# A change to a kernel

A Trainium2 kernel in raw Bass. Each change is traced through the code before it is run; then its result is given, and at the end why.

## The inputs

From the reference program:

~~~python
D_MODEL = 1024
BATCH = 1
SEQ = 512
DEPTH = 2
ATT_WIDTH = D_MODEL // 2
ATT_HEADS = 8
HEAD_DIM = ATT_WIDTH // ATT_HEADS
Q_BLOCK = 128
GMLP_WIDTH = D_MODEL // 4
GMLP_GROUPS = 4
GMLP_GROUP_DIM = GMLP_WIDTH // GMLP_GROUPS
CHUNK = 128
CONV_WIDTH = D_MODEL // 4
CONV_GROUPS = 4
CONV_K = 3
MIX_WIDTH = ATT_WIDTH + GMLP_WIDTH + CONV_WIDTH
SPLIT_SIZES = (ATT_WIDTH, ATT_WIDTH, ATT_WIDTH, ATT_HEADS,
               GMLP_WIDTH, GMLP_WIDTH,
               CONV_WIDTH, CONV_WIDTH, CONV_WIDTH)
IN_COLS = sum(SPLIT_SIZES)
PEER_HEADS = 8
N_KEYS = 128
N_EXPERTS = N_KEYS * N_KEYS
PEER_TOPK = 16
D_KEY = 256
D_HALF = D_KEY // 2
PEER_CHUNK = 128
EPS = 1e-6
kernel_name = "hybrid_fox_gmlp_conv_peer"
_drawn_inputs = setup_inputs
def setup_inputs(seed: int = 0) -> dict:
    key = jax.random.key(seed)
    ks = jax.random.split(key, 16)
    f32 = jnp.float32
    nrm = lambda k, shp: jax.random.normal(k, shp, dtype=f32)
    return {
        "x": nrm(ks[0], (BATCH, SEQ, D_MODEL)),
        "norm1_g": 1.0 + 0.05 * nrm(ks[1], (DEPTH, D_MODEL)),
        "w_in": nrm(ks[2], (DEPTH, D_MODEL, IN_COLS)) * D_MODEL ** -0.5,
        "b_forget": 3.0 + 0.5 * nrm(ks[3], (DEPTH, ATT_HEADS)),
        "sgu_norm_g": 1.0 + 0.05 * nrm(ks[4], (DEPTH, GMLP_WIDTH)),
        "w_spatial": nrm(ks[5], (DEPTH, GMLP_GROUPS, CHUNK, CHUNK)) * CHUNK ** -0.5,
        "b_spatial": 1.0 + 0.1 * nrm(ks[6], (DEPTH, GMLP_GROUPS, CHUNK)),
        "conv_w": nrm(ks[7], (DEPTH, CONV_K, CONV_WIDTH)) * CONV_K ** -0.5,
        "mix_norm_g": 1.0 + 0.05 * nrm(ks[8], (DEPTH, MIX_WIDTH)),
        "w_out": nrm(ks[9], (DEPTH, MIX_WIDTH, D_MODEL)) * MIX_WIDTH ** -0.5,
        "norm2_g": 1.0 + 0.05 * nrm(ks[10], (DEPTH, D_MODEL)),
        "w_query": nrm(ks[11], (DEPTH, D_MODEL, PEER_HEADS * D_KEY)) * D_MODEL ** -0.5,
        "sub_keys": nrm(ks[12], (DEPTH, 2, N_KEYS, D_HALF)) * D_HALF ** -0.5,
        "expert_u": nrm(ks[13], (DEPTH, N_EXPERTS, D_MODEL)) * D_MODEL ** -0.5,
        "expert_v": nrm(ks[14], (DEPTH, N_EXPERTS, D_MODEL)) * PEER_HEADS ** -0.5,
        "final_g": 1.0 + 0.05 * nrm(ks[15], (D_MODEL,)),
    }
def setup_inputs(seed=0):
    import zlib
    import numpy as np
    out = dict(_drawn_inputs(seed))
    spreads = {}
    factors = {}
    for name, (base, spread) in spreads.items():
        noise = np.random.default_rng([zlib.crc32(name.encode()), seed]).standard_normal(out[name].shape)
        drawn = base * np.exp(spread * noise) if base else spread * noise
        out[name] = __import__('jax').numpy.asarray(drawn.astype(out[name].dtype))
    for name, factor in factors.items():
        out[name] = (out[name] * factor).astype(out[name].dtype)
    return out
~~~

## The kernel

This version passes the check below. Parts that the changes do not touch are left out, as marked.

~~~python
from contextlib import ExitStack
from itertools import accumulate, chain
import concourse.bass as bass
from concourse import mybir
ALU = mybir.AluOpType
ACT = mybir.ActivationFunctionType
AX = mybir.AxisListType
F32 = mybir.dt.float32
BF16 = mybir.dt.bfloat16
U32 = mybir.dt.uint32
P = 128
HALF = P // 2
# ... lines 13 to 16 left out
FOUR = 4
PAIR = 512
NBUF = 9
UNITBUF = 3
RING = 4
SIDE = 2
GROUP = 1
WARM_START, WARM_NORM = 12, 3
BODY = 9
ACT_LAG, DVE_LAG, POOL_LAG = 3, 3, 8
ADD_AT = 1
VEC_LAG = 2
NORM_STEPS = 12
GAP = 10
GATE_STEPS = 6
SECOND_HEAD, SECOND_CHUNK = (0, 2), (10, 3)
REST = 20
LEAST = 400
UNIT_LOAD = 1500
P_STEP, PV_STEP, OUT_STEP, AT_STEP, ATT_TAIL = 2, 4, 5, 6, 7
def trunk_kernel(nc, x_d, norm1_g, w_in, b_forget, sgu_g, w_spatial, b_spatial, conv_w, mix_g, w_out,
                 norm2_g, w_query, sub_keys, uv, final_g, out_d):
    L = norm1_g.shape[0]
    T, D = x_d.shape
# ... lines 41 to 46 left out
    GG = w_spatial.shape[2]
# ... lines 48 to 52 left out
    KEYS = sub_keys.shape[3]
    NE = uv.shape[0] // L
    PH = w_query.shape[3] // 2 // P
    UNITS = 2 * PH
    K = 16
    SLOTS = PH * K
    HC = 2
    CHUNKS = PH // HC
    CS = HC * K
    SCALE = float(DH) ** -0.5
# ... lines 63 to 67 left out
    passes = [(l, tiles) for l in range(L) for tiles in runs[min(l, 1)]]
    NP = len(passes)
    MT = max(len(tiles) for _, tiles in passes)
    first_seq = [sum(len(tiles) for _, tiles in passes[:p]) for p in range(NP + 1)]
# ... lines 72 to 76 left out
    for p in range(1, NP - 1):
        if len(inputs[p]) == 1 and passes[p - 1][0] == passes[p][0] == passes[p + 1][0]:
            inputs[p], inputs[p + 1] = inputs[p] + inputs[p + 1], []
    in_seq = [sum(map(len, inputs[:p])) for p in range(NP + 1)]
# ... lines 81 to 85 left out
    def in_count(p):
        return sum(len(tiles) > 0 for tiles in inputs[:p + 1])
    def input_follows(p):
        return any(inputs[q] and passes[q][0] == passes[p][0] for q in range(p + 1, NP))
# ... lines 90 to 100 left out
    query_units = [[("QY", c, half) for c in range(0, NQ, 2) for half in range(2)],
                   [("QY", c, quarter) for c in range(0, NQ, FOUR) for quarter in range(4)]]
    first_units = [u for name in ("V", "Q", "K", "G", "CC", "CI", "CB") for u in in_units if u[0] == name]
    units_of = [(in_units if p else first_units) * (len(inputs[p]) > 0) + other_units + query_units[min(p, 1)]
                for p in range(NP)]
    units = [(p, *key) for p in range(NP) for key in units_of[p]]
    n_first = len(units_of[0])
    first_home = [("slot", 0), ("slot", 1), ("slot", 2), ("slot", 4), ("slot", 5), ("slot", 6), ("slot", 7), ("slot", 8),
                  ("ring", 0), ("ring", 1), ("ring", 2), ("slot", 3)]
    def home_of(n):
        return first_home[n % len(first_home)] if n < n_first else ("ring", (n - n_first) % UNITBUF)
    homes = [home_of(n) for n in range(len(units))]
    nth_in_home = [homes[:n].count(homes[n]) for n in range(len(units))]
    def unit_before(n):
        same = [m for m in range(n) if homes[m] == homes[n]]
        return units[same[-1]] if same else None
    def last_in_slot(k):
        return units[max(m for m in range(n_first) if homes[m] == ("slot", k))]
# ... lines 119 to 132 left out
        order = []
# ... lines 134 to 148 left out
    def turns_gates(p):
        return [("GM",)] + [("CS",)] * (len(inputs[p]) > 0) + [("GT",)]
    turns_beside = turns_in(order_in(0)[1], len(inputs[0])) + turns_gates(0)
    def beside(p, attention, other):
# ... lines 153 to 159 left out
        assert next(attention, None) is None and next(other, None) is None
    def turns(p):
        nt, ni = len(passes[p][1]), len(inputs[p])
        order = [("T1", i, f) for i in range(ni) for f in range(2)] + [("ZF",)] * (ni > 0) + turns_in(order_in(p)[0], ni)
# ... lines 164 to 218 left out
    weights_of = [step_weights(p) for p in range(NP)]
# ... lines 220 to 222 left out
    def slots_of(p):
        return len(passes[p][1]) * SLOTS
    def first_slot(p):
        return first_seq[p] * SLOTS
    NSLOTS = first_slot(NP)
    def first_scores(p):
        nt = len(passes[p][1])
        return len(weights_of[p]) - FOUR * unit_steps(nt) - tail_steps(p) + 2 * unit_steps(nt)
# ... lines 231 to 239 left out
    def steps_done(n):
        rest = list(accumulate(weights_of[0][steps_ahead():]))
        total = steps_ahead() + sum(v * REST <= rest[-1] * min(n + 1, REST) for v in rest)
        for p in range(1, NP):
            a, b = pace(p)
            total += sum(v * (b - a) <= sums_of[p][-1] * min(max(n + 1 - a, 0), b - a) for v in sums_of[p])
        return total + max(n + 1 - first_slot(NP - 1), 0)
    def due(n):
        return steps_done(n) if n >= 0 else steps_ahead()
    def on_vector(n):
        wide_inputs = 40 <= n < 88
        return (n % 2 == 1 if wide_inputs else n % 4 == 3) and 8 <= n < SLOTS - 16
    def sums_by_tensor(n):
        return sum(not on_vector(m) for m in range(n))
    def sums_by_vector(n):
        return sum(on_vector(m) for m in range(n))
    def route_at(r):
        seq = r // CHUNKS
        if r <= 1:
            return SECOND_HEAD if r == 0 else SECOND_CHUNK
        if seq in first_seq and r % CHUNKS == 0:
            return CS * r - 18, 2
        p = pass_of[seq]
        c = r - first_seq[p] * CHUNKS
        return first_slot(p) + 27 * (c - 1) + (5 if p == 0 else 0), 1
    def route_parts(r):
        return 26 if r else 19
    def routes(n):
        return [r for r in range(NSLOTS // CS) if 0 <= n - route_at(r)[0] < -(-route_parts(r) // route_at(r)[1])]
    def exp_slot(r):
        a, n = route_at(r)
        return a + (15 if r else 8) // n + 1
    def gates_no(r):
        return r + 1
    def chunk_no(seq, c):
        return CHUNKS * seq + c
    ctx = ExitStack()
    with ctx:
        def sb(name, shape, dt=F32):
            return ctx.enter_context(nc.sbuf_tensor(name, shape, dt))
        def sem(name):
            return ctx.enter_context(nc.semaphore(name))
# ... lines 282 to 285 left out
        arena = sb("arena", [P, NBUF, 2 * D])
        diag = sb("diag", [P, NBUF, HALF])
        wring = [sb(f"unit{n}", [P, DC * COLS]) for n in range(UNITBUF)]
# ... lines 289 to 292 left out
        scores = sb("scores", [P, 2, UNITS, KEYS])
# ... lines 294 to 302 left out
        onehot = sb("onehot", [P, CS * K])
        small = sb("small", [P, 320])
        ident = sb("ident", [P, P])
        identc = sb("identc", [P, HALF])
# ... lines 307 to 312 left out
        g1 = sb("g1", [P, L, DC])
        bsp = sb("bsp", [P, L, GG])
        mixg = sb("mixg", [P, L, DC])
        cw = sb("cw", [P, L, 3, CC])
        bf = sb("bf", [H, L])
        ones = sb("ones", [P, 2])
        carry = sb("carry", [P, CC, 2])
        iota = sb("iota", [P, K])
        gate = sb("gate", [P, 2, SLOTS])
        eidx = sb("eidx", [P, 2, SLOTS], U32)
        dots = sb("dots", [P, BODY])
        gelu = sb("gelu", [P, BODY])
        wts = sb("wts", [P, BODY])
        stat = sb("stat", [P, 112])
        neghalf = sb("neghalf", [P, 16])
        def cut(region, at, shape):
            n = 1
            for s in shape:
                n *= s
            v = region[:, at:at + n]
            if len(shape) == 2:
                v = v.rearrange("p (a b) -> p a b", a=shape[0])
# ... lines 335 to 340 left out
        for p in range(NP):
# ... lines 342 to 349 left out
            else:
                vn[p], at = cut(rflat, 2 * FOUR * MT * P, [nt, GW])
# ... lines 352 to 356 left out
            if wide(p):
                q0 = first_seq[p]
                own = scores[:, q0 % 2, :, :].rearrange("p u k -> p (u k)")
# ... lines 360 to 364 left out
            elif not n:
                kept = h_nat[first_seq[p] % 3]
                g_in[p] = [kept[:, i * 2 * GW:(i + 1) * 2 * GW] for i in range(nt)]
        prob, probT = {}, {}
        for p in range(NP):
# ... lines 370 to 374 left out
        def gates(p):
            if len(g_in[p]) == 1:
                return g_in[p][0].unsqueeze(1)
            return (ug[:] if inputs[p] else h_nat[first_seq[p] % 3].rearrange("p (i n) -> p i n", i=MT))
        qy, _ = cut(rflat, 0, [FOUR, 2 * MT * P])
# ... lines 380 to 384 left out
        vals, at = cut(sflat, at, [2 * HC, K])
        kidx, at = cut(sflat, at, [2 * HC, K])
        top, at = cut(sflat, at, [HC, K])
        tidx, at = cut(sflat, at, [HC, K])
        tsel, at = cut(sflat, at, [CS])
        tself, at = cut(sflat, at, [CS])
        epart, at = cut(sflat, at, [2, CS])
        assert at <= 320
        kidx, tidx, tsel = kidx.bitcast(U32), tidx.bitcast(U32), tsel.bitcast(U32)
# ... lines 394 to 396 left out
        ss2, r2 = stat[:, 4:6], stat[:, 96:96 + L * TILES]
# ... lines 398 to 404 left out
        s_g1 = sem("norm1_gain_loaded")
        s_const = sem("const_loaded")
        s_layer = sem("layer_const_loaded")
        s_gain = sem("gain_loaded")
        s_setup = sem("setup_done")
        s_mask = sem("spatial_mask_done")
        s_unit = [sem(f"unit{n}_loaded") for n in range(UNITBUF)]
        s_early = [sem(f"unit_in_slot{n}_loaded") for n in range(NBUF)]
        s_wf = sem("forget_weights_loaded")
        s_half = sem("first_rows_multiplied")
        s_scored = sem("scores_in_psum")
        s_taken = sem("scores_taken")
        full = [sem(f"bank{n}_full") for n in range(RING + SIDE)]
        free = [sem(f"bank{n}_free") for n in range(RING + SIDE)]
# ... lines 419 to 432 left out
        s_nmax = sem("row_max_ready")
        s_pv = sem("head_out_in_psum")
        s_oh = sem("heads_out_ready")
        s_x = sem("x_mixed")
        s_sc = sem("exp_scores_ready")
        s_idx = sem("expert_numbers_ready")
        s_first = sem("first_expert_numbers_ready")
        s_gates = sem("gates_ready")
        s_gexp = sem("gate_logits_ready")
        s_land = [sem(f"slot_landed{n}") for n in range(NBUF)]
        s_dot = sem("dot_ready")
        s_ge = sem("expert_gelu_ready")
        s_wt = sem("expert_weight_ready")
        s_dg = sem("diag_ready")
# ... lines 447 to 469 left out
                eng.wait_ge(s_vsum, sums_by_vector(n + 1))
            else:
                eng.wait_ge(s_used, sums_by_tensor(n + 1))
        def unit_no(p, *key):
            return units.index((p, *key))
        def unit_rows(n):
            where, k = homes[n]
            return wring[k][:] if where == "ring" else arena[:, k, :]
        def unit_loaded(n):
            where, k = homes[n]
            return s_unit[k] if where == "ring" else s_early[k]
        def wait_unit_used(eng, p, name, f, half):
            if shares_banks(p, name, f, half):
                before = [u for u in units[:unit_no(p, name, f, half)] if shares_banks(*u)]
                eng.wait_ge(s_half, len(before) + 1)
                return
            if name == "O":
                key = ({3: "OC", 2: "OG", 1: "OA"}[f], N_OUT - 1)
            elif name == "QY" and p:
                key = (name, f + FOUR - 1)
            elif half is None:
# ... lines 491 to 494 left out
        def wait_unit(eng, p, *key):
# ... lines 496 to 499 left out
            if key[2] is None:
                return unit_rows(n).rearrange("p (c n) -> p c n", c=DC)
            return unit_rows(n).rearrange("p (c n) -> p c n", c=DC // 2)
        squares_before = [in_seq[p] + 3 * first_seq[p] for p in range(NP + 1)]
        roots_before = [3 * p + sum(len(tiles) > 0 for tiles in inputs[:p]) for p in range(NP + 1)]
# ... lines 505 to 509 left out
        def all_steps(dense, last_norms):
            for p in range(NP):
                yield from dense(p)
            yield from last_norms(NP - 1)
        def advance(work, n, count):
            for _ in range(n):
                if next(work, None) is None:
# ... lines 517 to 520 left out
        def _(sp):
            def load_unit(p, name, f, half):
                l, n = passes[p][0], unit_no(p, name, f, half)
                if unit_before(n):
                    wait_unit_used(sp, *unit_before(n))
# ... lines 526 to 531 left out
                width = D if name == "O" else COLS if half is None else PAIR
                rows = slice(0, DC) if half is None else slice(half * DC // 2, (half + 1) * DC // 2)
                if name == "O":
                    rows, f = slice(2 * f, 2 * f + 2), 0
                elif name == "QY" and p:
                    width, rows = FOUR * COLS, slice(2 * half, 2 * half + 2)
                sp.dma_start(unit_rows(n).rearrange("p (c n) -> p c n", n=width),
                             w[l, :, rows, o + f * COLS:o + f * COLS + width]).then_inc(unit_loaded(n), 16)
            def load_forget(p):
                if p:
                    wait_full(sp, made_by(p - 1), "ZF")
                sp.dma_start(wf[:], w_in[passes[p][0], :, :, O_F:O_F + H]).then_inc(s_wf, 16)
            def load_layer(p):
                l = passes[p][0]
                if p:
                    wait_full(sp, p - 1, "GM")
                    sp.wait_ge(s_scored, NQ * p)
                    sp.wait_ge(s_vn, p)
                sp.dma_start(wsp[:], w_spatial[l]).then_inc(s_layer, 16)
                sp.dma_start(sgu_b[:], sgu_g[l:l + 1, :].broadcast_to([P, GW])).then_inc(s_layer, 16)
                sp.dma_start(keysT[:], sub_keys[l]).then_inc(s_layer, 16)
            def load_gain(p):
                if p:
                    sp.wait_ge(s_h, 2 * first_seq[p])
                l = passes[p][0]
                sp.dma_start(gain[:], norm2_g[l:l + 1, :].broadcast_to([P, D])).then_inc(s_gain, 16)
            def load_x(t):
                sp.dma_start(x[:, t, :], x_d[t * P:(t + 1) * P, :]).then_inc(s_xin[t], 16)
            for t in passes[0][1]:
                load_x(t)
            for p in range(NP):
                if p and inputs[p]:
                    load_forget(p)
                for k, key in enumerate(units_of[p]):
                    load_unit(p, *key)
                    if p == 0 and k == 0:
                        sp.dma_start(g1[:], norm1_g.rearrange("l (c p) -> p l c", p=P),
                                     allow_slow_non_contiguous=True).then_inc(s_g1, 16)
                    if p == 0 and k == 1:
                        load_forget(0)
                        sp.dma_start(bf[:], b_forget.rearrange("l h -> h l"), allow_slow_non_contiguous=True).then_inc(s_const, 16)
                    if p == 0 and k == 4:
                        sp.dma_start(mixg[:], mix_g.rearrange("l p c -> p l c")).then_inc(s_const, 16)
                        sp.dma_start(bsp[:], b_spatial.rearrange("l p g -> p l g")).then_inc(s_const, 16)
                        sp.dma_start(cw[:], conv_w.rearrange("l p a c -> p l a c")).then_inc(s_const, 16)
                    if k == (UNITBUF - 1 if p else 5) and opens_layer(p):
                        load_layer(p)
                    if key == ("K", 0, 1) and opens_layer(p):
                        load_gain(p)
                    if p == 0 and key == ("O", 3, None):
                        for t in range(TILES):
                            if t not in passes[0][1]:
                                load_x(t)
            sp.wait_ge(s_h, 2 * first_seq[NP])
            sp.dma_start(gain[:], final_g.rearrange("(a d) -> a d", a=1).broadcast_to([P, D])).then_inc(s_gain, 16)
            for t in range(TILES):
                sp.wait_ge(s_out, t + 1)
                sp.dma_start(out_d[t * P:(t + 1) * P, :], fin[:, t % MT, :]).then_inc(s_st[t % MT], 16)
            for t in range(MT):
                sp.wait_ge(s_st[t], 16 * len(range(t, TILES, MT)))
        @block.gpsimd
        def _(pool):
            nc.gpsimd.memset(ident[:], 0.0).then_inc(s_setup, 1)
            nc.gpsimd.memset(causal[:], 0.0).then_inc(s_setup, 1)
            nc.gpsimd.memset(ones[:], 1.0).then_inc(s_setup, 1)
            nc.gpsimd.memset(neghalf[:], -0.5).then_inc(s_setup, 1)
            nc.gpsimd.iota(iota[:], pattern=[[1, K]], base=0, channel_multiplier=0,
                           allow_small_or_imprecise_dtypes=True).then_inc(s_setup, 1)
            pool.wait_ge(s_setup, 5)
            nc.gpsimd.affine_select(out=ident[:], in_=ident[:], compare_op=ALU.not_equal, fill=1.0, base=0,
                                    pattern=[[-1, P]], channel_multiplier=1).then_inc(s_setup, 1)
            nc.gpsimd.affine_select(out=causal[:], in_=causal[:], compare_op=ALU.is_ge, fill=MASKED,
                                    base=0, pattern=[[-1, P]], channel_multiplier=1).then_inc(s_setup, 1)
            pool.wait_ge(s_setup, 7)
            nc.gpsimd.tensor_copy(ident16[:], ident[:]).then_inc(s_setup, 1)
            for j in range(2):
                own = slice(j * HALF, (j + 1) * HALF)
# ... lines 609 to 619 left out
            def dense(p):
# ... lines 621 to 630 left out
                def input_products(names):
                    for name, f in names:
                        for e in range(unit_steps(ni)):
                            if (name, e) == ("CC", 1):
                                inverse_roots(gr[:, 0:nt * GG])
                                if opens_layer(p):
                                    pool.wait_ge(s_layer, 16 * 3 * (l + 1))
                                    nc.gpsimd.affine_select(out=wsp[:], in_=wsp[:], compare_op=ALU.is_ge, fill=0.0, base=0,
                                                            pattern=[[0, GG], [1, P]], channel_multiplier=-1).then_inc(s_mask, 1)
                            yield 1
                first, other = order_in(p)
                yield from input_products(first)
# ... lines 643 to 648 left out
                for f in range(N_OUT):
                    yield from idle(sum(out_steps(nt, name) for name in OUT_PARTS))
                yield from idle(NORM_STEPS + 2 * nt + 3)
                inverse_roots(r2[:, first_seq[p]:first_seq[p] + nt])
# ... lines 653 to 664 left out
            for n in range(NSLOTS):
                advance(work, due(n - POOL_LAG) - count[0], count)
                seq, j = n // SLOTS, n % SLOTS
                if j % CS == 0 and n:
                    pool.wait_ge(s_idx, HC * (chunk_no(seq, j // CS) + 1))
                elif n == 0:
                    pool.wait_ge(s_first, 1)
                elif n in (K // 2, K):
                    pool.wait_ge(s_idx, n // K + 1)
                if n >= NBUF:
                    wait_summed(pool, n - NBUF)
                else:
                    wait_unit_used(pool, *last_in_slot(n))
                pool.nop(nofuse=True)
                nc.gpsimd.indirect_dma_start(
                    arena[:, n % NBUF, :], None, uv,
                    bass.IndirectOffsetOnAxis(ap=eidx[:, seq % 2, j:j + 1], axis=0)).then_inc(s_land[n % NBUF], 16)
            advance(work, 10 ** 6, count)
            for t in passes[NP - 1][1]:
                advance(final(t), 10 ** 6, count)
        @block.scalar
        def _(act):
            steps = [0]
            def step(ins):
                steps[0] += 1
                ins.then_inc(s_act, 1)
                act.wait_ge(s_act, steps[0])
# ... lines 692 to 711 left out
            def dense(p):
                l, tiles = passes[p]
                nt, t0, q0 = len(tiles), tiles[0], first_seq[p]
                ni = len(inputs[p])
                N, M = nt * P, ni * P
                for i, t in enumerate(inputs[p]):
                    if l == 0:
                        act.wait_ge(s_xin[t], 16)
                    else:
                        act.wait_ge(s_xe, first_seq[0] + (l - 1) * TILES + t + 1)
# ... lines 722 to 730 left out
                first, other = order_in(p)
# ... lines 732 to 734 left out
                def input_products(names):
                    for name, f in names:
                        for e in range(unit_steps(ni)):
                            if (name, f, e) == (*first[0], 0):
# ... lines 739 to 743 left out
                            last = unit_steps(ni) - 1
# ... lines 745 to 810 left out
                            copy_out(probT[p][:, v % 2, 0:(tiles[v // H] + 1) * P], p, "P", v)
# ... lines 812 to 828 left out
                def take_scores(c):
                    act.wait_ge(s_scored, NQ * p + c + 1)
                    for i in range(nt):
                        seq = q0 + i
                        if c == 0 and seq >= 2:
                            act.wait_ge(s_idx, HC * (chunk_no(seq - 2, CHUNKS - 1) + 1))
# ... lines 835 to 852 left out
                last = 2 * unit_steps(nt) - 1
                for c in range(0, NQ, 2):
                    for e in range(last + 1):
# ... lines 856 to 861 left out
                        elif c and e >= last - 1:
                            k = c + e - last + 1
# ... lines 864 to 871 left out
            def final(t):
                act.wait_ge(s_xe, (L - 1) * TILES + t + 1)
# ... lines 874 to 883 left out
            for n in range(0, NSLOTS, GROUP):
                seq, j, b = n // SLOTS, n % SLOTS, n % BODY
                for g in range(GROUP):
                    advance(work, due(n + g - ACT_LAG) - count[0], count)
                    for r in routes(n + g):
                        if exp_slot(r) == n + g:
                            gate_exp(gates_no(r), r // CHUNKS, 0 if r else 1, HC)
# ... lines 891 to 894 left out
                elif j % CS == 0:
                    act.wait_ge(s_gates, gates_no(chunk_no(seq, j // CS)) + 1)
                group = slice(b, b + GROUP)
# ... lines 898 to 904 left out
                if on_vector(n):
                    continue
                act.wait_ge(s_wt, n + GROUP)
                if n >= NBUF:
                    wait_summed(act, n - NBUF)
                for g in range(GROUP):
                    nc.scalar.activation(diag[:, (n + g) % NBUF, :], identc[:], ACT.Copy,
                                         scale=wts[:, b + g:b + g + 1]).then_inc(s_dg, 1)
            advance(work, 10 ** 6, count)
            for t in passes[NP - 1][1]:
                advance(final(t), 10 ** 6, count)
        @block.vector
        def _(dve):
            V = nc.vector
            steps = [0]
            def step(ins):
                steps[0] += 1
                ins.then_inc(s_vec, 1)
                dve.wait_ge(s_vec, steps[0])
            step(V.memset(thirds[:], 0.0))
            step(V.memset(picks[:], 0.0))
            dve.wait_ge(s_setup, 8)
            for k in range(3):
                step(V.tensor_copy(picks[32 * k:32 * k + H, :], ident16[0:H, 0:H]))
            roots = [0]
            def mean_square(dst, src, width):
                return V.tensor_scalar(dst, src, 1.0 / width, EPS, ALU.mult, ALU.add)
            def ask_roots(ins):
# ... lines 933 to 938 left out
            def take_gates(seq, c, lo, hi, nth):
                dve.wait_ge(s_sc, nth + 1)
                step(V.tensor_reduce(dn[:, lo:hi], top[:, lo:hi, :], AX.X, ALU.add))
                step(V.reciprocal(dn[:, lo:hi], dn[:, lo:hi]))
                V.tensor_tensor(gate[:, seq % 2, c * CS + lo * K:c * CS + hi * K].rearrange("p (h k) -> p h k", h=hi - lo),
                                top[:, lo:hi, :], dn[:, lo:hi].unsqueeze(2).broadcast_to([P, hi - lo, K]),
                                ALU.mult).then_inc(s_gates, 1)
            def routing(l, seq, c):
                r = chunk_no(seq, c)
                lo = 0 if r else 1
                for k in range(lo, HC):
                    yield from topk_head(seq, c * HC + k, k)
                ask_exp(lo, HC)
                yield 1
                yield from expert_numbers(l, seq, c, lo, HC)
                take_gates(seq, c, lo, HC, gates_no(r))
            def first_head(l, seq):
                W = K // 2
                dve.wait_ge(s_taken, NQ * pass_of[seq] + 1)
                halves = [(scores[:, seq % 2, f, :], vals[:, f, :], kidx[:, f, :]) for f in range(2)]
# ... lines 959 to 963 left out
                step(V.tensor_tensor(s.rearrange("p (a b) -> p a b", a=W),
                                     vals[:, 0, 0:W].unsqueeze(2).broadcast_to([P, W, W]),
                                     vals[:, 1, 0:W].unsqueeze(1).broadcast_to([P, W, W]), ALU.add))
# ... lines 967 to 974 left out
                step(V.tensor_tensor(s.rearrange("p (a b) -> p a b", a=K),
                                     vals[:, 0, :].unsqueeze(2).broadcast_to([P, K, K]),
                                     vals[:, 1, :].unsqueeze(1).broadcast_to([P, K, K]), ALU.add))
# ... lines 978 to 980 left out
                eight_numbers(l, seq, W, K).then_inc(s_idx, 1)
                dve.wait_ge(s_idx, 1)
            def eight_numbers(l, seq, at, width):
# ... lines 984 to 986 left out
                for half in range(2):
# ... lines 988 to 992 left out
                    step(V.tensor_copy(epart[:, half, 0:width], kidx[:, half, 0:width]))
                    step(V.tensor_tensor(oh, iota[:, 0:width].unsqueeze(1).broadcast_to([P, W, width]),
                                         self.unsqueeze(2).broadcast_to([P, W, width]), ALU.is_equal))
                    step(V.tensor_tensor(oh, oh, epart[:, half, 0:width].unsqueeze(1).broadcast_to([P, W, width]), ALU.mult))
                    step(V.tensor_reduce(epart[:, half, K:K + W], oh, AX.X, ALU.add))
                number = epart[:, 0, K:K + W]
                step(V.scalar_tensor_tensor(out=number, in0=number, scalar=float(KEYS), in1=epart[:, 1, K:K + W],
                                            op0=ALU.mult, op1=ALU.add))
                step(V.tensor_scalar(number, number, float(l * NE), None, ALU.add))
                return V.tensor_copy(eidx[:, seq % 2, at:at + W], number)
            def topk_head(seq, h, k):
                dve.wait_ge(s_taken, NQ * pass_of[seq] + h + 1)
                for half in range(2):
                    s, v, n = scores[:, seq % 2, 2 * h + half, :], vals[:, 2 * k + half, :], kidx[:, 2 * k + half, :]
# ... lines 1007 to 1014 left out
                step(V.tensor_tensor(s.rearrange("p (a b) -> p a b", a=K),
                                     vals[:, 2 * k, :].unsqueeze(2).broadcast_to([P, K, K]),
                                     vals[:, 2 * k + 1, :].unsqueeze(1).broadcast_to([P, K, K]), ALU.add))
# ... lines 1018 to 1025 left out
            def expert_numbers(l, seq, c, lo, hi):
                n, k = hi - lo, slice(lo * K, hi * K)
# ... lines 1028 to 1030 left out
                for half in range(2):
                    if half == 0:
                        step(V.tensor_scalar(sel, places, 4, None, ALU.logical_shift_right))
# ... lines 1034 to 1037 left out
                    ep = epart[:, half, k]
# ... lines 1039 to 1041 left out
                    step(V.tensor_tensor(oh, iota[:].unsqueeze(1).broadcast_to([P, n * K, K]),
                                         self.unsqueeze(2).broadcast_to([P, n * K, K]), ALU.is_equal))
                    yield 1
                    step(V.tensor_tensor(oh4, oh4, ep3.unsqueeze(2).broadcast_to([P, n, K, K]), ALU.mult))
                    yield 1
                    step(V.tensor_reduce(ep, oh, AX.X, ALU.add))
                    yield 1
                step(V.scalar_tensor_tensor(out=epart[:, 0, k], in0=epart[:, 0, k], scalar=float(KEYS),
                                            in1=epart[:, 1, k], op0=ALU.mult, op1=ALU.add))
                step(V.tensor_scalar(epart[:, 0, k], epart[:, 0, k], float(l * NE), None, ALU.add))
                V.tensor_copy(eidx[:, seq % 2, c * CS + lo * K:c * CS + hi * K], epart[:, 0, k]).then_inc(s_idx, n)
                dve.wait_ge(s_idx, HC * chunk_no(seq, c) + hi)
            def dense(p):
                l, tiles = passes[p]
                nt, t0, q0 = len(tiles), tiles[0], first_seq[p]
                ni = len(inputs[p])
                N, M = nt * P, ni * P
                done = squares_before[p]
                q = made_by(p)
                def square_v():
                    wait_freed(dve, q, "G", len(inputs[q]) - 1 if not ni else nt - 1)
                    step(V.tensor_tensor(vn[p], gates(p)[:, :, GW:2 * GW], gates(p)[:, :, GW:2 * GW], ALU.mult))
                def ask_gate_roots():
                    step(V.tensor_reduce(gs[:, 0:nt * GG], vn[p].rearrange("p i (g d) -> p (i g) d", g=GG),
                                         AX.X, ALU.add))
                    ask_roots(mean_square(gr[:, 0:nt * GG], gs[:, 0:nt * GG], GD))
                def norm_v():
                    dve.wait_ge(s_rms, roots[0])
                    dve.wait_ge(s_layer, 16 * 3 * (l + 1))
                    step(V.tensor_tensor(vn[p].rearrange("p i (g d) -> p i g d", g=GG),
                                         gates(p)[:, :, GW:2 * GW].rearrange("p i (g d) -> p i g d", g=GG),
                                         gr[:, 0:nt * GG].rearrange("p (i g) -> p i g", i=nt).unsqueeze(3)
                                         .broadcast_to([P, nt, GG, GD]), ALU.mult))
                    V.tensor_tensor(vn[p], vn[p], sgu_b[:].unsqueeze(1).broadcast_to([P, nt, GW]), ALU.mult)\
# ... lines 1076 to 1090 left out
                for i in range(ni):
                    for f in range(2):
                        b = wait_full(dve, p, "T1", i, f)
                        is_free(V.tensor_tensor(h_in[p][i][:, f * 4:(f + 1) * 4, :],
                                                b[:].rearrange("p (c n) -> p c n", c=4),
                                                g1[:, l, f * 4:(f + 1) * 4].unsqueeze(2).broadcast_to([P, 4, P]),
                                                ALU.mult), p, "T1", i, f)
                        yield 1
                if ni:
# ... lines 1100 to 1104 left out
                    is_free(V.tensor_scalar(z0, b[0:H, 0:M], bf[:, l:l + 1], None, ALU.add), p, "ZF")
                    wait_freed(dve, p, "ZF")
                    V.scalar_tensor_tensor(out=z1, in0=z0, scalar=-1.0, in1=z0, op0=ALU.mult, op1=ALU.min).then_inc(s_zf, 1)
                    yield 1
                last = unit_steps(ni) - 1
                first, other = order_in(p)
                def input_products(names):
                    for name, f in names:
                        for e in range(unit_steps(ni)):
# ... lines 1114 to 1162 left out
                            if (name, e) == ("CB", last):
                                y = y_cv[p]
                                if wide(p):
# ... lines 1166 to 1171 left out
                                    V.tensor_tensor(mix[p][0], y[:, :, 0:P],
                                                    mixg[:, l, AC + GC:DC].unsqueeze(2).broadcast_to([P, CC, P]),
                                                    ALU.mult).then_inc(s_cv, 1)
                                else:
# ... lines 1176 to 1179 left out
                                    V.tensor_tensor(mixC[:, :, 0:M], y, mixg[:, l, AC + GC:DC].unsqueeze(2).broadcast_to([P, CC, M]),
                                                    ALU.mult).then_inc(s_cv, 1)
                            yield 1
                def gates_out():
# ... lines 1184 to 1193 left out
                    if wide(p):
                        b = wait_full(dve, p, "CS")
                        V.tensor_copy(ssm[:, 4:5], b[:, 0:1])
                        is_free(V.tensor_copy(ssc[:, 0:ni - 1], b[:, 1:ni]), p, "CS")
                    elif ni:
                        b = wait_full(dve, p, "CS")
                        is_free(V.tensor_copy(ssm[:, 4:4 + nt], b[:, 0:nt]), p, "CS")
# ... lines 1201 to 1205 left out
                def attention():
                    for s in range(nt * H + ATT_TAIL):
# ... lines 1208 to 1224 left out
                        if s == nt * H + ATT_TAIL - 1:
                            dve.wait_ge(s_sq, done + ni + 2 * nt)
                            wait_freed(dve, q, "CS")
# ... lines 1228 to 1247 left out
                for name, f in out_order:
# ... lines 1249 to 1265 left out
                    if name == "OA" and f % 2:
# ... lines 1267 to 1269 left out
                        cols = slice((f - 1) * COLS, (f + 1) * COLS)
                        for i, t in enumerate(tiles):
                            V.tensor_tensor(h_nat[(q0 + i) % 3][:, cols], x[:, t, cols], gain[:, cols],
                                            ALU.mult).then_inc(s_h, 1)
# ... lines 1274 to 1284 left out
            def add_experts(seq, t):
                dve.wait_ge(s_used, sums_by_tensor((seq + 1) * SLOTS))
                if sums_by_vector((seq + 1) * SLOTS):
                    dve.wait_ge(s_vsum, sums_by_vector((seq + 1) * SLOTS))
                low, high = slice(0, HALF), slice(HALF, P)
                first, second = slice(0, D // 2), slice(D // 2, D)
                V.tensor_tensor(x[low, t, first], acc[0][low, :], x[low, t, first], ALU.add)
                V.tensor_tensor(x[high, t, second], acc[1][low, :], x[high, t, second], ALU.add)
                V.tensor_tensor(x[low, t, second], acc[0][high, :], x[low, t, second], ALU.add)
                step(V.tensor_tensor(x[high, t, first], acc[1][high, :], x[high, t, first], ALU.add))
                dve.nop().then_inc(s_xe, 1)
            def add_weighted(n):
                t = tile_of[n // SLOTS]
# ... lines 1298 to 1300 left out
                V.scalar_tensor_tensor(out=x[:, t, :], in0=arena[:, n % NBUF, D:2 * D], scalar=wts[:, n % BODY:n % BODY + 1],
                                       in1=x[:, t, :], op0=ALU.mult, op1=ALU.add).then_inc(s_vsum, 1)
            def final(t):
                yield from idle(3)
                dve.wait_ge(s_sq, squares_before[NP] + t + 1)
# ... lines 1306 to 1308 left out
                dve.wait_ge(s_gain, 16 * (L + 1))
                if t >= MT:
                    dve.wait_ge(s_st[t % MT], 16 * (t // MT))
                V.scalar_tensor_tensor(out=fin[:, t % MT, :], in0=x[:, t, :], scalar=rf[:, t:t + 1],
                                       in1=gain[:], op0=ALU.mult, op1=ALU.mult).then_inc(s_out, 1)
# ... lines 1314 to 1321 left out
            for n in range(NSLOTS):
                seq, j = n // SLOTS, n % SLOTS
                for r in routes(n):
                    if n == route_at(r)[0]:
                        plan[r] = routing(passes[0][0] + r // CHUNKS // TILES, r // CHUNKS, r % CHUNKS)
                    for _ in range(route_at(r)[1]):
                        next(plan[r], None)
                advance(work, due(n - DVE_LAG) - count[0], count)
                dve.wait_ge(s_land[n % NBUF], 16 * (n // NBUF + 1))
                uu = arena[:, n % NBUF, 0:D]
                V.tensor_tensor_reduce(out=uu, in0=uu, in1=h_nat[seq % 3], scale=1.0, scalar=0.0,
                                       op0=ALU.mult, op1=ALU.add,
                                       accum_out=dots[:, n % BODY:n % BODY + 1]).then_inc(s_dot, 1)
                if n >= VEC_LAG and on_vector(n - VEC_LAG):
                    add_weighted(n - VEC_LAG)
                if j == ADD_AT and seq:
                    add_experts(seq - 1, tile_of[seq - 1])
            assert all(next(r, None) is None for r in plan.values())
            add_experts(NSLOTS // SLOTS - 1, tile_of[-1])
            advance(work, 10 ** 6, count)
            for t in passes[NP - 1][1]:
                advance(final(t), 10 ** 6, count)
        @block.tensor
        def _(pe):
            def mm(out, lhsT, rhs, start, stop):
                return nc.tensor.matmul(out, lhsT, rhs, start=start, stop=stop)
            def dense(p):
                l, tiles = passes[p]
                nt, t0, q0 = len(tiles), tiles[0], first_seq[p]
# ... lines 1351 to 1440 left out
                first, other = order_in(p)
# ... lines 1442 to 1447 left out
                def gates_out():
# ... lines 1449 to 1457 left out
                    if ni:
                        pe.wait_ge(s_cvsq, in_count(p))
                        b = wait_free(pe, p, "CS")
# ... lines 1461 to 1557 left out
                if p == 0:
                    wait_freed(pe, p, "CS")
# ... lines 1560 to 1654 left out
def kernel(x, norm1_g, w_in, b_forget, sgu_norm_g, w_spatial, b_spatial, conv_w, mix_norm_g, w_out,
# ... lines 1656 to 1662 left out
    L, D = norm1_g.shape
# ... lines 1664 to 1690 left out
~~~

## The check

Each version is built for the chip and then run in the instruction-level simulator with its race detector on. The run must end, and the outputs must be finite and agree with the reference within bounds. A version can fail by a data race, a semaphore race, a deadlock, NaN or inf, wrong values, a read of memory that it has not written, or a refusal by the build. The simulator fills memory that was never written with NaN and refuses most reads of bytes that still belong to an earlier tile.

## Change 1, to the kernel above

~~~diff
--- before.py
+++ after.py
@@ -25,6 +25,8 @@
 BODY = 9
 ACT_LAG, DVE_LAG, POOL_LAG = 3, 3, 8
 ADD_AT = 1
+ASIDE_FROM, ASIDE_EVERY = 64, 4
+OUTSIDE = float(1 << 20)
 VEC_LAG = 2
 NORM_STEPS = 12
 GAP = 10
@@ -264,6 +266,16 @@
         return first_slot(p) + 27 * (c - 1) + (5 if p == 0 else 0), 1
     def route_parts(r):
         return 26 if r else 19
+    def aside(n):
+        seq, j = n // SLOTS, n % SLOTS
+        if seq < first_seq[NP] - 1 or j < ASIDE_FROM or j % ASIDE_EVERY:
+            return None
+        return (j - ASIDE_FROM) // ASIDE_EVERY
+    def aside_rows(g):
+        first = HALF * (g // 8) + FOUR * (g % 8)
+        return slice(first, first + FOUR)
+    def landed(n):
+        return sum(16 * (1 if aside(m) is None else 2) for m in range(n % NBUF, n + 1, NBUF))
     def routes(n):
         return [r for r in range(NSLOTS // CS) if 0 <= n - route_at(r)[0] < -(-route_parts(r) // route_at(r)[1])]
     def exp_slot(r):
@@ -325,6 +337,10 @@
         wts = sb("wts", [P, BODY])
         stat = sb("stat", [P, 112])
         neghalf = sb("neghalf", [P, 16])
+        row_data = sb("row_data", [P, 12])
+        row_no, share_no, outside = row_data[:, 0:1], row_data[:, 1:3], row_data[:, 4:12]
+        side_no = sb("side_no", [P, 16], U32)
+        side_low = sb("side_low", [FOUR, 16], U32)
         def cut(region, at, shape):
             n = 1
             for s in shape:
@@ -437,6 +453,8 @@
         s_sc = sem("exp_scores_ready")
         s_idx = sem("expert_numbers_ready")
         s_first = sem("first_expert_numbers_ready")
+        s_rows = sem("row_numbers_ready")
+        s_side = [sem(f"side_numbers_moved{n}") for n in range(2)]
         s_gates = sem("gates_ready")
         s_gexp = sem("gate_logits_ready")
         s_land = [sem(f"slot_landed{n}") for n in range(NBUF)]
@@ -584,6 +602,12 @@
                                 load_x(t)
             sp.wait_ge(s_h, 2 * first_seq[NP])
             sp.dma_start(gain[:], final_g.rearrange("(a d) -> a d", a=1).broadcast_to([P, D])).then_inc(s_gain, 16)
+            last = first_seq[NP] - 1
+            for c in range(ASIDE_FROM // CS, CHUNKS):
+                sp.wait_ge(s_idx, HC * (chunk_no(last, c) + 1))
+                for n in range(last * SLOTS + c * CS, last * SLOTS + (c + 1) * CS, ASIDE_EVERY):
+                    g = aside(n)
+                    sp.dma_start(side_low[:, g:g + 1], side_no[aside_rows(g), g:g + 1]).then_inc(s_side[g // 8], 16)
             for t in range(TILES):
                 sp.wait_ge(s_out, t + 1)
                 sp.dma_start(out_d[t * P:(t + 1) * P, :], fin[:, t % MT, :]).then_inc(s_st[t % MT], 16)
@@ -597,6 +621,8 @@
             nc.gpsimd.memset(neghalf[:], -0.5).then_inc(s_setup, 1)
             nc.gpsimd.iota(iota[:], pattern=[[1, K]], base=0, channel_multiplier=0,
                            allow_small_or_imprecise_dtypes=True).then_inc(s_setup, 1)
+            nc.gpsimd.iota(row_no, pattern=[[0, 1]], base=0, channel_multiplier=1,
+                           allow_small_or_imprecise_dtypes=True).then_inc(s_rows, 1)
             pool.wait_ge(s_setup, 5)
             nc.gpsimd.affine_select(out=ident[:], in_=ident[:], compare_op=ALU.not_equal, fill=1.0, base=0,
                                     pattern=[[-1, P]], channel_multiplier=1).then_inc(s_setup, 1)
@@ -676,9 +702,20 @@
                 else:
                     wait_unit_used(pool, *last_in_slot(n))
                 pool.nop(nofuse=True)
+                g = aside(n)
+                if g is None:
+                    nc.gpsimd.indirect_dma_start(
+                        arena[:, n % NBUF, :], None, uv,
+                        bass.IndirectOffsetOnAxis(ap=eidx[:, seq % 2, j:j + 1], axis=0)).then_inc(s_land[n % NBUF], 16)
+                    continue
                 nc.gpsimd.indirect_dma_start(
                     arena[:, n % NBUF, :], None, uv,
-                    bass.IndirectOffsetOnAxis(ap=eidx[:, seq % 2, j:j + 1], axis=0)).then_inc(s_land[n % NBUF], 16)
+                    bass.IndirectOffsetOnAxis(ap=eidx[:, seq % 2, j:j + 1], axis=0),
+                    bounds_check=L * NE - 1, oob_is_err=False).then_inc(s_land[n % NBUF], 16)
+                pool.wait_ge(s_side[g // 8], 16 * 8)
+                nc.gpsimd.indirect_dma_start(
+                    arena[aside_rows(g), n % NBUF, :], None, uv,
+                    bass.IndirectOffsetOnAxis(ap=side_low[:, g:g + 1], axis=0)).then_inc(s_land[n % NBUF], 16)
             advance(work, 10 ** 6, count)
             for t in passes[NP - 1][1]:
                 advance(final(t), 10 ** 6, count)
@@ -923,6 +960,11 @@
                 dve.wait_ge(s_vec, steps[0])
             step(V.memset(thirds[:], 0.0))
             step(V.memset(picks[:], 0.0))
+            dve.wait_ge(s_rows, 1)
+            step(V.tensor_copy(side_no[:, 0:1], row_no))
+            step(V.tensor_scalar(side_no[:, 0:1], side_no[:, 0:1], 2, None, ALU.logical_shift_right))
+            step(V.tensor_copy(share_no[:, 0:1], side_no[:, 0:1]))
+            step(V.tensor_scalar(share_no[:, 1:2], share_no[:, 0:1], -8.0, None, ALU.add))
             dve.wait_ge(s_setup, 8)
             for k in range(3):
                 step(V.tensor_copy(picks[32 * k:32 * k + H, :], ident16[0:H, 0:H]))
@@ -1049,6 +1091,11 @@
                 step(V.scalar_tensor_tensor(out=epart[:, 0, k], in0=epart[:, 0, k], scalar=float(KEYS),
                                             in1=epart[:, 1, k], op0=ALU.mult, op1=ALU.add))
                 step(V.tensor_scalar(epart[:, 0, k], epart[:, 0, k], float(l * NE), None, ALU.add))
+                if aside(seq * SLOTS + c * CS) is not None:
+                    g, every = aside(seq * SLOTS + c * CS), epart[:, 0, 0:CS:ASIDE_EVERY]
+                    step(V.tensor_copy(side_no[:, g:g + 8], every))
+                    step(V.tensor_scalar(outside, iota[:, g:g + 8], share_no[:, g // 8:g // 8 + 1], OUTSIDE, ALU.is_equal, ALU.mult))
+                    step(V.tensor_tensor(every, every, outside, ALU.add))
                 V.tensor_copy(eidx[:, seq % 2, c * CS + lo * K:c * CS + hi * K], epart[:, 0, k]).then_inc(s_idx, n)
                 dve.wait_ge(s_idx, HC * chunk_no(seq, c) + hi)
             def dense(p):
@@ -1327,7 +1374,7 @@
                     for _ in range(route_at(r)[1]):
                         next(plan[r], None)
                 advance(work, due(n - DVE_LAG) - count[0], count)
-                dve.wait_ge(s_land[n % NBUF], 16 * (n // NBUF + 1))
+                dve.wait_ge(s_land[n % NBUF], landed(n))
                 uu = arena[:, n % NBUF, 0:D]
                 V.tensor_tensor_reduce(out=uu, in0=uu, in1=h_nat[seq % 3], scale=1.0, scalar=0.0,
                                        op0=ALU.mult, op1=ALU.add,
~~~

### Trace

1. The hunks in order.
   - Constants `ASIDE_FROM, ASIDE_EVERY` and `OUTSIDE`.
   - Functions `aside`, `aside_rows`, `landed`.
   - SBUF tensors `row_data` (views `row_no`, `share_no`, `outside`), `side_no`, `side_low`.
   - Semaphores `s_rows` and `s_side[0..1]`.
   - SP: waits on `s_idx`, then 16 tiny DMAs `side_no` -> `side_low`.
   - Pool setup: one more iota.
   - Pool gather loop: a bounded gather plus a four-row gather into the same arena slot.
   - Vector setup: fills `share_no`.
   - `expert_numbers`: writes `side_no` and adds 2^20 to some numbers.
   - Vector main loop: the wait becomes `landed(n)`.

2. Which slots are aside? PH = 8 and K = 16 give SLOTS = 128, CS = 32, CHUNKS = 4. With two layers of four tiles, first_seq[NP] = 8, so the last seq is 7 and NSLOTS = 1024. `aside(n)` is not None for j = 64, 68, ..., 124, so g = 0..15. Chunk 2 holds g 0..7 and chunk 3 (j = 96) starts at g = 8. Both starts satisfy `j % ASIDE_EVERY == 0`, so the test in `expert_numbers` fires exactly for c = 2 and c = 3 of seq 7.

3. Do the marked rows match the separately fetched rows? `aside_rows(0)` = 0:4, `aside_rows(7)` = 28:32, `aside_rows(8)` = 64:68, `aside_rows(15)` = 92:96. On Vector, share_no[:,0] = row >> 2. For g = 0, iota 0..7 equals row >> 2 on rows 4g..4g+3. For g = 8, iota 8..15 is compared with (row >> 2) - 8, so row >> 2 = 16..23, rows 64..95: column 8 marks 64..67 and column 15 marks 92..95. The two sets agree at first, middle and last.

4. Shapes and types. `epart[:, 0, 0:CS:ASIDE_EVERY]` has 8 columns, `outside` is row_data[:, 4:12], also 8, and `side_no[:, g:g+8]` reaches 16 of 16. The chunks have lo = 0 because r is 30 and 31, so k covers 0:32. A marked number is at most 32767 + 1048576, below 2^24, hence exact in fp32 and through the conversion to U32. The tensor_scalar takes one fp32 [P,1] pointer and one immediate, which VectorE accepts. The U32 right shift by 2 has the form of the shift by 4 already applied to `places`.

5. First writers. `row_no` is written by the Pool iota and read after `dve.wait_ge(s_rows, 1)`; only that iota raises it. The Vector chain goes through `step`, which waits for completion each time, so the same-engine reads that the Trainium skill calls stale without a semaphore do not arise. `share_no[:,1:2]` is filled before the main loop. `side_no` columns 0..7 are rewritten before their DMA.

6. Is `side_no` complete when SP reads it? The copy to `side_no` is a `step`, and the later eidx copy raises `s_idx`. Counts: chunk 0 contributes 1 from `first_head` and n = 1 from `expert_numbers`, later chunks 2 each, so after chunk r the value is 2(r+1). SP waits `HC * (chunk_no(7, c) + 1)` = 62 and 64, which are the right values. While c = 3 writes columns 8..15, SP's pending reads for c = 2 touch columns 0..7 only.

7. Is `side_low` complete when Pool reads it? Each s_side semaphore gets 8 DMAs of 16, and Pool waits 128. The DMA page of the Trainium skill warns that an intermediate count with several DMAs in flight proves nothing; here the wait is for the sum of all increments, so every transfer has landed. The eight destinations are separate columns. All partition starts in the DMAs are plain dim-0 slices of four.

8. Can the s_side wait deadlock? Pool at n = 960 needs SP past `wait_ge(s_h, 16)`, the gain load and s_idx 62. The s_h increments come from the dense work of the last pass, required before seq 7's dots. s_idx 62 is already demanded of Pool itself at j = 64. SP's later waits on s_out come after all 16 small DMAs in its program. s_idx 64 likewise precedes Pool's n = 992. Could the Vector routing of chunk 3 depend on the chunk 2 slots landing? It is interleaved with dots, and chunk 3 starts at 27 * (c - 1) relative slots or similar, ahead of its use. Pool needs only s_side[0] for chunk 2, so there is no loop.

9. Landing counts. `landed(n)` sums 16 or 32 over m in the slot's residue class up to n. For n = 960 (slot 6), the predecessors 6, 15, ..., 951 are not aside: 106 of them, 1696, plus 32 = 1728. The next user, 969, is not aside (j = 73), so 1744. Pool issues a slot's next gather only after `wait_summed(pool, n - NBUF)`, which follows the dot that waited for both landings, so no later increments can meet the earlier wait. Does anything else wait on `s_land`? The printed consumers reach the arena through dot, weight and diag semaphores; Tensor's gather loop is left out.

10. The two gathers into one slot. The first has destination `arena[:, n % NBUF, :]`, the second `arena[aside_rows(g), n % NBUF, :]`, with no wait on the first between them. By the Trainium skill's DMA page two DMAs on one queue are not ordered. Do they write common bytes? The first has `bounds_check=L * NE - 1` = 32767 and `oob_is_err=False`; the four rows carry at least 1048576, so they are meant to be dropped and only 124 rows written. The other four come from the second gather with unmarked numbers from `side_no`. The bytes actually written are disjoint and either order gives the same result. A detector going by the declared destination would see an overlap. The Trainium skill does not say how a skipped index is treated, so this stays open as the chief risk.

11. Would a skipped row expose stale bytes? The dot waits for both transfers, so all 128 rows hold fresh data. The slot was freed by `wait_summed` before either gather, and the extra gather sits behind the same wait. The second gather has its own `side_low[:, g:g+1]` on four partitions, matching four destination rows; order inside the four is kept by the copy (row first+i to partition i).

12. Space and names. The new tensors hold 48 + 64 + 64 = 176 bytes per partition, and there are three new semaphores; the total cannot be formed from printed lines. `last` in SP and `g` in Pool are assigned before use in the printed code.

13. Weighing: numbers, counts and waits agree everywhere traced. The riskiest new access is the four-row gather over a slot whose main gather is still in flight; `bounds_check=L * NE - 1, oob_is_err=False` with `OUTSIDE` keeps the written rows apart. The forecast is a pass, with a reported data race on the arena slot as the main alternative.

Verdict before the run: it passes the check (chance of passing: 62 in 100).

### Result

The version failed with a data race.

~~~text
RaceCondition: Single-core race (core 0)
WRITE(arena) without proper synchronization with prior op WRITE(arena) that updates slot_landed6 to 1712, but this WRITE only waited on slot_landed6 >= 1696. Both are SDMA packets (numbered per (queue, engine) ring, over the whole run, in the order their producers registered them): prior is packets on SWDGE queue 0 (qPoolDynamic) engines 0,1,2,3,4,5,6,7,8,9,10,11,12,13,14,15 (#960 on engine 0); current is packets on SWDGE queue 0 (qPoolDynamic) engines 0,1,2,3 (#961 on engine 0): the two DMAs spray these bytes over their engines differently (or the simulator does not know which engine moves wh [cut]
Prior Instruction I-5211 :  PL DMACopy out=[dt.float32@arena_set+12288:[[18432, 128], [1, 2048]]] in=[dt.float32@in_uv_set:[[2048, 32768], [1, 2048]], dt.uint32@eidx_set+192:[[256, 128], [1, 1]], R[Pool_val_32767_5209]] queue=qPoolDynamic mode=Copy oob_is_err=False cce_op=AluOpType.bypass single_packet=False ant_dge_precooked=False  update:S[slot_landed6]+=16
Current Instruction I-5215 :  PL DMACopy out=[dt.float32@arena_set+12288:[[18432, 4], [1, 2048]]] in=[dt.float32@in_uv_set:[[2048, 32768], [1, 2048]], dt.uint32@side_low_set:[[16, 4], [1, 1]], R[Pool_last_index_5213]] queue=qPoolDynamic mode=Copy oob_is_err=True cce_op=AluOpType.bypass single_packet=False ant_dge_precooked=False  update:S[slot_landed6]+=16
~~~

## Trying a fix

Step 10 named this fault as the open risk. I-5211 is the main gather, which takes `slot_landed6` to 1712; I-5215, the four-row gather, waited only for 1696. A repair must supply `landed(n) - 16`, here 1712, before the second gather; the message is cut.

~~~diff
--- before.py
+++ after.py
@@ -714,4 +714,6 @@
                     bounds_check=L * NE - 1, oob_is_err=False).then_inc(s_land[n % NBUF], 16)
                 pool.wait_ge(s_side[g // 8], 16 * 8)
+                pool.wait_ge(s_land[n % NBUF], landed(n) - 16)
+                pool.nop(nofuse=True)
                 nc.gpsimd.indirect_dma_start(
                     arena[aside_rows(g), n % NBUF, :], None, uv,
~~~

For slot 960 `landed(n) - 16` is 1712, the full count of the main gather, and the second gather's own 16 come after the wait, so every aside slot is ordered. Vector's count of 1728 and the space are unchanged. The main gather needs nothing that Pool issues later, so no deadlock follows. Remaining risks are the simulator's handling of skipped indices and a left-out wait on `s_land`; both seem smaller than the closed race. Chance of passing: 85 in 100.

The patched version passed the check.

The run confirms that a wait on the main gather's landing, before each four-row gather, removes the reported race and brings no deadlock in the simulator; the patched version was not run on a chip. The separate fetch of the marked rows stays. Given up is the overlap of the two gathers into one slot, which is more order than the bytes need if skipped rows really stay unwritten. The wait stands in Pool's own stream, so everything that Pool issues later is held until the main gather has landed as well. The pass does not show that the skipped rows stay unwritten, because the four-row gather now lands last and replaces whatever those rows held.

## Why change 1 failed

The message prints the first gather's destination with all 128 partitions, despite `oob_is_err=False`, and the second's with four of them. Those four are exactly the rows whose numbers `OUTSIDE` puts out of bounds, so the checker counted them as written by the first gather too. The Trainium skill's DMA page adds that issue order on one queue does not order two writes. Before the change each slot had one gather at a time, and `wait_summed` or, for the first users, `wait_unit_used` kept it behind the slot's earlier use.

Chip harm is unclear. If indices above `L * NE - 1` leave their rows unwritten, the bytes are disjoint. If they do not, the rows can be corrupted.

The trace in hindsight. Step 10 found the exact pair, saw that no wait separates them and cited the right ordering rule. It then said "The bytes actually written are disjoint", which rests on the intended effect of `OUTSIDE` with `oob_is_err=False` and is not shown by the code. Step 13 said that "waits agree everywhere traced", although step 10 had found a pair of writes with no wait between them, and forecast a pass, weighting the intent above the printed patterns.

Before the run, the code showed that the first destination names every partition of the slot, and that which rows drop out depends on values in `eidx`. Those are data, while the order of the writes needs a wait on `s_land[n % NBUF]` or an explicit drain between the gathers. Change 1 has neither, and the patched version adds the wait.

Step 11 closed the slot's reuse correctly, but `wait_summed` orders both gathers only against older users, not against each other. The landing counts of step 9 recount correctly.

To carry over. When a change adds a second DMA whose destination pattern shares bytes with that of a DMA still in flight, look for a wait on the first one's completion semaphore. Two DMAs into one buffer that do not both transpose and whose patterns share no bytes need no such wait. Do not let out-of-bounds indices in the data stand in for it, since this checker judged the declared destination.
